# A change to a kernel

A Trainium2 kernel in Tile. Each change is traced through the code before it is run; then its result is given, and at the end why.

## The inputs

From the reference program:

~~~python
D_MODEL = 1024
BATCH = 1
SEQ = 512
DEPTH = 1
N_HEADS = 8
HEAD_DIM = 64
N_KV_GROUPS = 2
HEADS_PER_GROUP = N_HEADS // N_KV_GROUPS
ATTN_WIDTH = N_HEADS * HEAD_DIM
KV_WIDTH = N_KV_GROUPS * HEAD_DIM
CMP_BLOCK = 32
CMP_STRIDE = 16
CMP_HIDDEN = 128
SEL_BLOCK = 64
SEL_TOP = 16
WINDOW = 512
Q_CHUNK = 64
FORCE_BONUS = 1.0e4
NEG_INF = -1.0e30
CONV_CH = 512
CONV_WIDTH = 31
FFN_DIM = 2816
FFN_CONV_WIDTH = 3
NORM_EPS = 1e-6
IN_SIZES = (ATTN_WIDTH, KV_WIDTH, KV_WIDTH, KV_WIDTH, KV_WIDTH, KV_WIDTH, KV_WIDTH,
            3 * N_HEADS, 2 * CONV_CH, 2 * D_MODEL)
N_IN = sum(IN_SIZES)
DEPTH_2 = 2
GRID_W = 64
Q_BLOCK = 128
EPS = 1e-6
ROPE_THETA = 10000.0
A_HEADS = 8
A_KV_HEADS = 2
A_GROUPS = A_HEADS // A_KV_HEADS
A_Q = A_HEADS * HEAD_DIM
A_KV = A_KV_HEADS * HEAD_DIM
A_OUT = A_Q
B_HEADS = 8
B_NOPE = 64
B_ROPE = 32
B_V = 64
B_Q_LORA = 256
B_KV_LORA = 128
B_OUT = B_HEADS * B_V
C_HEADS = 16
C_KV_HEADS = 4
C_GROUPS = C_HEADS // C_KV_HEADS
WINDOW_2 = 128
def setup_inputs(seed=0):
    out = dict(first_inputs(seed))
    for name, value in second_inputs(seed + 1).items():
        if name != "x":
            out[name + "_2"] = value
    return out
def setup_inputs(seed=0):
    import zlib
    import numpy as np
    out = dict(_drawn_inputs(seed))
    spreads = {}
    factors = {'cmp_pe_k': 8.0,
     'cmp_pe_v': 2.926,
     'conv_dw_b': 3.756,
     'conv_ln_g': 2.813,
     'conv_ln_b': 7.92,
     'ffn_dw_b': 4.115,
     'norm_w_2': 8.0,
     'ada_b_2': 4.52,
     'a_q_norm_2': 8.0,
     'a_k_norm_2': 8.0,
     'b_q_lora_norm_2': 8.0,
     'b_kv_lora_norm_2': 8.0,
     'b_w_uq_2': 3.18,
     'b_w_uk_2': 3.374,
     'c_sink_2': 8.0,
     'final_norm_2': 2.842}
    for name, (base, spread) in spreads.items():
        noise = np.random.default_rng([zlib.crc32(name.encode()), seed]).standard_normal(out[name].shape)
        drawn = base * np.exp(spread * noise) if base else spread * noise
        out[name] = __import__('jax').numpy.asarray(drawn.astype(out[name].dtype))
    for name, factor in factors.items():
        out[name] = (out[name] * factor).astype(out[name].dtype)
    return out
~~~

## The kernel

This version passes the check below.

~~~python
from contextlib import ExitStack
import numpy as np
import concourse.bacc as bacc
import concourse.bass as bass
import concourse.tile as tile
from concourse import mybir
from concourse.bass_utils import run_bass_kernel_spmd
F32 = mybir.dt.float32
F32R = mybir.dt.float32r
I32 = mybir.dt.int32
AF = mybir.ActivationFunctionType
OP = mybir.AluOpType
AX = mybir.AxisListType
S = 512
D = 1024
KT = D // 128
FFN = 2816
FT = FFN // 128
EPS = 1e-6
BIG = 1e30
VEC = {}
for _name, _n in (("g1", 8), ("g2", 8), ("fg", 8), ("fn", 8), ("c", 8), ("nw", 16), ("adab", 48),
                  ("cw", 124), ("cb", 4), ("lng", 4), ("lnb", 4), ("fw", 132), ("fb", 44),
                  ("cqg", 2), ("ckvg", 1), ("pek", 16), ("pev", 16)):
    VEC[_name] = (sum(n for _, n in VEC.values()), _n)
NVEC = sum(n for _, n in VEC.values())
CST = []
for _part in ((("ident", 128), ("sl1", 8), ("sl2", 16), ("rowok", 1)),
              (("causal", 512), ("cmp", 128)),
              (("window", 384), ("axc", 256), ("axs", 256), ("rtc", 128), ("rts", 128))):
    _d = {}
    for _name, _n in _part:
        _d[_name] = (sum(n for _, n in _d.values()), _n)
    CST.append(_d)
NCST = [sum(n for _, n in d.values()) for d in CST]
def build(ctx, tc, I, out):
    nc = tc.nc
    PE, A, V, G = nc.tensor, nc.scalar, nc.vector, nc.gpsimd
    count = [0]
    pools = {}
    PSUM = bass.MemoryType.PSUM
    def pool(name, bufs, space=None):
        p = tc.tile_pool(name=name, bufs=bufs) if space is None else tc.tile_pool(name=name, bufs=bufs, space=space)
        pools[name] = ctx.enter_context(p)
    for name, bufs in (("k", 1), ("x", 8), ("h", 47), ("m", 8), ("p", 10), ("t", 6), ("wr", 2), ("wh", 4),
                       ("wl", 4), ("b", 2), ("r", 1), ("s", 8), ("z", 4)):
        pool(name, bufs)
    BANKS = (("pg", 2), ("ps", 2), ("pt", 3), ("po", 1))
    for name, bufs in BANKS:
        pool(name, bufs, PSUM)
    def new(p, shape=(128, 512), dt=F32, tag=None):
        count[0] += 1
        return pools[p].tile(list(shape), dt, tag=tag or p, name=f"{p}{count[0]}")
    def f(ap):
        return ap.bitcast(F32)
    cst = [new("k", (128, NCST[0]), tag="cst"), None, None]
    vec = new("k", (128, NVEC), tag="vec")
    row = new("k", (128, 144), tag="row")
    X = [new("x") for _ in range(KT)]
    nc.sync.dma_start(X[0], I["xT"][0:128, :])
    nc.sync.dma_start(vec[:, 0:8], I["vec"][:, 0:8])
    def cv(name, i=0, n=1):
        o = VEC[name][0] + i
        return vec[:, o:o + n]
    def cc(name, i=0, n=None):
        for t, d in zip(cst, CST):
            if name in d:
                o, m = d[name]
                return t[:, o + i:o + i + (m if n is None else n)]
    def load_constants(z):
        cst[z] = new("k", (128, max(NCST[1:])), tag="cstz")
        nc.sync.dma_start(cst[z][:, 0:NCST[z]], I[f"cst{z}"])
    ident = cc("ident")
    ones = new("k", (128, 128), tag="ones")
    V.memset(ones, 1.0)
    wpools = [[("t", "wh", "wl", G), ("t", "wh", "wl", V), ("wr", "wh", "wl", G)]]
    wcount = [0]
    def wload(src, kt, n, p=None):
        wcount[0] += 1
        pr, ph, pl, eng = wpools[0][wcount[0] % len(wpools[0])]
        if p:
            ph, pl = p
        raw = new(pr, (128, 512))
        hi = new(ph, (128, 512), F32R)
        lo = new(pl, (128, 512), F32R)
        z = kt * n
        nc.sync.dma_start(raw[:, :z], src.rearrange("p k n -> p (k n)"))
        A.activation(hi[:, :z], raw[:, :z], AF.Copy)
        eng.tensor_sub(lo[:, :z], raw[:, :z], f(hi[:, :z]))
        return [(hi[:, i * n:(i + 1) * n], lo[:, i * n:(i + 1) * n]) for i in range(kt)]
    def wsplit(src, kt, n, p=None):
        w = []
        step = max(1, 512 // n)
        for k in range(0, kt, step):
            w += wload(src[:, k:min(kt, k + step), :], min(kt, k + step) - k, n, p[k // step] if isinstance(p, list) else p)
        return w
    def mm3(ps, ls, rs, start=True, stop=True):
        n = len(ls)
        for i, ((lh, ll), (rh, rl)) in enumerate(zip(ls, rs)):
            PE.matmul(ps, ll, rh, start=start and i == 0, stop=False)
            PE.matmul(ps, lh, rl, start=False, stop=False)
            PE.matmul(ps, lh, rh, start=False, stop=stop and i == n - 1)
    gcount = [0]
    WIDE = [x for x in ("pg", "ps") for _ in range(dict(BANKS)[x])]
    WIDE = WIDE[::2] + WIDE[1::2]
    def gemm_bank():
        return new("pg")
    def wide_bank():
        gcount[0] += 1
        return new(WIDE[gcount[0] % len(WIDE)])
    def split(src, scale=None, lo_engine=None, shape=(128, 512), p="h"):
        hi = new(p, shape, F32R)
        lo = new(p, shape, F32R)
        if scale is None:
            A.activation(hi, src, AF.Copy)
            (lo_engine or V).tensor_sub(lo, src, f(hi))
        else:
            A.activation(hi, src, AF.Copy, scale=scale)
            V.scalar_tensor_tensor(lo, src, scale, f(hi), op0=OP.mult, op1=OP.subtract)
        return hi, lo
    def newton(x):
        n = x.shape[1]
        y = new("s", (128, 20))[:, :n]
        t = new("s", (128, 20))[:, :n]
        V.tensor_scalar(y.bitcast(I32), x.bitcast(I32), -0.5, float(0x5F3759DF), op0=OP.mult, op1=OP.add)
        for _ in range(3):
            V.tensor_mul(t, y, y)
            V.scalar_tensor_tensor(t, t, -0.5, x, op0=OP.mult, op1=OP.mult)
            V.scalar_tensor_tensor(y, t, 1.5, y, op0=OP.add, op1=OP.mult)
        return y
    def rsqrt(src, scale, eps):
        x = new("s", (128, 20))[:, :src.shape[1]]
        V.tensor_scalar(x, src, scale, eps, op0=OP.mult, op1=OP.add)
        return newton(x)
    def row_bcast(col, tag="ps"):
        ps = new(tag)
        for i in range(col.shape[1]):
            PE.matmul(ps[:, i * 128:(i + 1) * 128], col[:, i:i + 1].to_broadcast([128, 128]), ident,
                      start=True, stop=True)
        return ps
    def to_sbuf(ps, tag="R"):
        t = new("r", tag=tag)
        V.tensor_copy(t, ps)
        return t
    class Squares:
        def __init__(self, a=0, b=512):
            self.c = slice(a, b)
            self.acc = self.last = None
        def put(self, t):
            if self.acc is None:
                self.acc = t
            else:
                if self.last is not None:
                    if not self.own:
                        t0, self.acc = self.acc, new("z", (128, 542))[:, 0:512]
                        V.tensor_add(self.acc[:, self.c], t0[:, self.c], self.last[:, self.c])
                        self.own = True
                    else:
                        V.tensor_add(self.acc[:, self.c], self.acc[:, self.c], self.last[:, self.c])
                self.last = t
        own = False
        def add(self, src, scale=1.0):
            t = new("p")
            A.activation(t[:, self.c], src[:, self.c], AF.Square, scale=scale)
            self.put(t)
        def sums(self):
            st = new("ps")
            n = 0
            for i in range(self.c.start, self.c.stop, 128):
                PE.matmul(st[:, n:n + 1], self.acc[:, i:i + 128], ones[:, 0:1], start=True, stop=False)
                PE.matmul(st[:, n:n + 1], self.last[:, i:i + 128], ones[:, 0:1], start=False, stop=True)
                n += 1
            return st[:, 0:n]
    def stack_q(src, r0, scale):
        st = new("h", dt=F32R)
        o = 64 - r0
        A.activation(st[r0:r0 + 64], src[r0:r0 + 64], AF.Copy, scale=scale)
        V.scalar_tensor_tensor(st[o:o + 64], src[r0:r0 + 64], scale, f(st[r0:r0 + 64]),
                               op0=OP.mult, op1=OP.subtract)
        return st
    def stack_k(src, r0, n=512, dst=None):
        kh, kl = dst or (new("h", dt=F32R), new("h", dt=F32R))
        o = 64 - r0
        A.activation(kh[r0:r0 + 64, :n], src[r0:r0 + 64, :n], AF.Copy)
        V.tensor_sub(kl[r0:r0 + 64, :n], src[r0:r0 + 64, :n], f(kh[r0:r0 + 64, :n]))
        A.activation(kh[o:o + 64, :n], src[r0:r0 + 64, :n], AF.Copy)
        V.tensor_copy(kl[o:o + 64, :n], f(kl[r0:r0 + 64, :n]))
        return kh, kl
    def stack_v(src, heads, dst):
        s3 = src.rearrange("p (h d) -> p h d", d=64)
        A.activation(dst[:, :, 0:64], s3, AF.Copy)
        V.tensor_sub(dst[:, :, 64:128], s3, f(dst[:, :, 0:64]))
    def transpose_bank(parts):
        ps = new("pt")
        n = 0
        for src, o in parts:
            PE.transpose(ps[:, o:o + 128], src, ident)
            n = max(n, o + 128)
        hi = new("t", dt=F32R)
        lo = new("t", dt=F32R)
        A.activation(hi[:, :n], ps[:, :n], AF.Copy)
        V.tensor_sub(lo[:, :n], ps[:, :n], f(hi[:, :n]))
        return hi, lo
    def pv(o, v, pt, a, b, pa, start, stop):
        for z, t in enumerate(pt):
            PE.matmul(o[:, a:b], v, t[:, pa:pa + b - a], start=start and z == 0, stop=stop and z == 1)
    def o_half(o, head, dst):
        r0 = 64 * (head % 2)
        z = 64 - r0
        t = new("t")
        A.activation(t[r0:r0 + 64], o[z:z + 64], AF.Copy)
        V.tensor_add(dst[r0:r0 + 64], o[r0:r0 + 64], t[r0:r0 + 64])
    xg = []
    w0 = []
    for k in range(KT):
        if k:
            nc.sync.dma_start(X[k], I["xT"][k * 128:(k + 1) * 128, :])
        hi = new("h", dt=F32R)
        lo = new("h", dt=F32R)
        A.activation(hi, X[k], AF.Copy, scale=cv("g1", k))
        V.scalar_tensor_tensor(lo, X[k], cv("g1", k), f(hi), op0=OP.mult, op1=OP.subtract)
        xg.append((hi, lo))
        if k in (0, 2, 4, 6):
            w0 += wload(I["w_q"][k // 4][:, 2 * k % 8:2 * k % 8 + 4, :], 4, 128, ("m", "m"))
    pkv = []
    for b in range(2):
        pkv.append(gemm_bank())
        mm3(pkv[b], w0[8 * b:8 * b + 8], xg)
    total = Squares()
    for k in range(KT):
        total.add(X[k])
    nc.sync.dma_start(cst[0], I["cst0"])
    r1 = rsqrt(total.sums(), 1.0 / D, EPS)
    R1 = to_sbuf(row_bcast(r1, "pt"))
    def gemm(src, xs, kt=KT, bank=gemm_bank):
        w = wsplit(src, kt, 128)
        ps = bank()
        mm3(ps, w, xs)
        return ps
    def windows(ps, pe):
        t = new("p")
        V.tensor_mul(t, ps, R1)
        th, tl = split(t, p="p")
        Z = []
        for z in range(2):
            zh = new("h", (128, 8, 64), F32R)
            zl = new("h", (128, 8, 64), F32R)
            pz = pe[:, 8 * z:8 * z + 8]
            A.activation(zh[:, :, 63], pz, AF.Copy)
            V.tensor_sub(zl[:, :, 63], pz, f(zh[:, :, 63]))
            for zz, ss in ((zh, th), (zl, tl)):
                V.tensor_scalar(zz[:, :, 31], pz, 0.0, None, op0=OP.mult)
                for g in range(2):
                    for o in range(2):
                        dst = zz[64 * o:64 * o + 64, :, g * 32:g * 32 + 31]
                        src = f(ss[64 * g:64 * g + 64, 16 * o:16 * o + 496]).rearrange("p (n r) -> p r n", r=16)
                        src = src[:, 8 * z:8 * z + 8, :]
                        if zz is zh:
                            V.tensor_copy(dst, src)
                        else:
                            A.activation(dst, src, AF.Copy)
            Z += [(zh[:, r, :], zl[:, r, :]) for r in range(8)]
        return Z
    def compressed(Z, w1):
        hp = gemm_bank()
        for r in range(0, 16, 2):
            wcount[0] += 1
            pr, p, _, eng = wpools[0][wcount[0] % len(wpools[0])]
            raw = new(pr, (128, 2, 128))
            w = new(("wh", "wl")[r // 2 % 2], (128, 2, 256), F32R)
            nc.sync.dma_start(raw, w1[:, r:r + 2, :])
            A.activation(w[:, :, 0:128], raw, AF.Copy)
            eng.tensor_sub(w[:, :, 128:256], raw, f(w[:, :, 0:128]))
            for i in range(2):
                for z in range(2):
                    PE.matmul(hp[0:64, 0:256], Z[r + i][z], w[:, i, :], start=r + i + z == 0, stop=r + i + z == 16)
        t = new("p")
        A.activation(t[0:64, 0:256], hp[0:64, 0:256], AF.Copy)
        hp = gemm_bank()[:, 0:64]
        for z in range(2):
            PE.matmul(hp, t[0:64, z * 128:(z + 1) * 128], ident[0:64, 0:64], start=z == 0, stop=z == 1)
        pc = new("s", (128, 1))
        V.tensor_copy(pc, hp[:, 63:64])
        hid = new("p", (128, 64))
        A.activation(hid, hp, AF.Gelu_apprx_tanh, bias=pc)
        V.memset(hid[:, 31:32], 0.0)
        V.memset(hid[:, 63:64], 0.0)
        hh, hl = split(hid, shape=(128, 64), p="p")
        return hh, hl
    KB = []
    wk = [wsplit(I["w_q"][2 + b], KT, 128) for b in range(2)]
    wv = wsplit(I["w_v"], KT, 280, ("m", "h"))
    nc.sync.dma_start(vec[:, 8:NVEC], I["vec"][:, 8:NVEC])
    w2r = new("z", (128, 542))[:, 0:128]
    nc.sync.dma_start(w2r[:, 0:64], I["cmp_k_w2"])
    nc.sync.dma_start(w2r[:, 64:128], I["cmp_v_w2"])
    w2h, w2l = split(w2r, shape=(128, 128), p="z")
    w2k, w2v = [(w2h[:, i:i + 64], w2l[:, i:i + 64]) for i in (0, 64)]
    ZK = windows(pkv[0], cv("pek", 0, 16))
    ZV = windows(pkv[1], cv("pev", 0, 16))
    for b in range(2):
        ps = new("ps")
        mm3(ps, wk[b], xg)
        t = new("p")
        V.tensor_mul(t, ps, R1)
        KB.append([stack_k(t, 0), stack_k(t, 64)])
    def natural(w, xs, n, i, bank=gemm_bank):
        ps = bank()
        mm3(ps[:, 0:n], [(xh[:, i * 128:(i + 1) * 128], xl[:, i * 128:(i + 1) * 128]) for xh, xl in xs], w)
        return ps
    load_constants(1)
    nc.sync.dma_start(row, I["row"])
    VB = []
    GN = new("k", (128, 4, 24), tag="gates")
    for i in range(4):
        ps = natural(wv, xg, 280, i)
        t = new("p")
        A.activation(t[:, 0:280], ps[:, 0:280], AF.Copy, scale=r1[:, i:i + 1])
        vt = new("h", (128, 4, 128), F32R)
        stack_v(t[:, 0:256], 4, vt)
        VB.append(vt)
        A.activation(GN[:, i, :], t[:, 256:280], AF.Sigmoid)
    zs, conv = [], []
    def conv_input(c):
        pa = gemm(I["w_u"][2 * c], xg)
        ta = new("p")
        V.tensor_mul(ta, pa, R1)
        pgt = gemm(I["w_u"][2 * c + 1], xg)
        tg = new("p")
        V.tensor_mul(tg, pgt, R1)
        A.activation(tg, tg, AF.Sigmoid)
        z = new("z", (128, 542))
        V.memset(z[:, 0:30], 0.0)
        G.tensor_mul(z[:, 30:542], ta, tg)
        zs.append(z)
        y = new("h")
        A.activation(y, z[:, 0:512], AF.Identity, bias=cv("cb", c), scale=cv("cw", c * 31))
        conv.append(y)
    def query_pair(m):
        ps = gemm(I["w_q"][4 + m], xg)
        t = new("p")
        V.tensor_mul(t, ps, R1)
        return [stack_q(t, 0, 0.125), stack_q(t, 64, 0.125)]
    def group_compressed(g, q):
        bias = new("b")
        b4 = bias.rearrange("p (i h n) -> p i h n", i=4, h=4)
        for i in range(4):
            G.tensor_tensor(b4[:, i], cc("cmp", i * 32, 32).unsqueeze(1).to_broadcast([128, 4, 32]),
                            cc("sl1", 4 * g, 4).unsqueeze(2).to_broadcast([128, 4, 32]), op=OP.mult)
        p = new("p")[:, 0:512]
        p3 = p.rearrange("p (a n) -> p a n", n=32)
        for y in range(2):
            ps = new("ps")
            for i in range(2):
                for h in range(4):
                    o = i * 256 + h * 64
                    PE.matmul(ps[:, o:o + 64], q[h][:, (2 * y + i) * 128:(2 * y + i + 1) * 128], KC[:, g],
                              start=True, stop=True)
            s4 = ps.rearrange("p (a z n) -> p a z n", z=2, n=32)
            pa = p3[:, 8 * y:8 * y + 8]
            V.tensor_tensor(pa, s4[:, :, 0], bias.rearrange("p (a n) -> p a n", n=32)[:, 8 * y:8 * y + 8], op=OP.add)
            V.tensor_tensor(pa, pa, s4[:, :, 1], op=OP.add)
        mx = new("s", (128, 16))
        sm = new("s", (128, 16))
        V.tensor_reduce(out=mx, in_=p3, op=OP.max, axis=AX.X)
        V.tensor_tensor(p3, p3, mx.unsqueeze(2).to_broadcast([128, 16, 32]), op=OP.subtract)
        A.activation(p, p, AF.Exp)
        V.tensor_reduce(out=sm, in_=p3, op=OP.add, axis=AX.X)
        V.reciprocal(sm, sm)
        s3 = sm.rearrange("p (i h) -> p i h", i=4)
        V.tensor_tensor(s3, s3, GN[:, :, 12 * g:12 * g + 12:3], op=OP.mult)
        V.tensor_scalar(sm[:, 0:4], sm[:, 0:4], cc("rowok"), None, op0=OP.mult)
        G.tensor_tensor(p3, p3, sm.unsqueeze(2).to_broadcast([128, 16, 32]), op=OP.mult)
        ct = new("pt")
        for i in range(4):
            PE.transpose(ct[:, i * 128:(i + 1) * 128], p[:, i * 128:(i + 1) * 128], ident)
        return split(ct)
    QG = [query_pair(0)]
    hk = compressed(ZK, I["cmp_k_w1"])
    kp = gemm_bank()
    mm3(kp[0:64, 0:64], [w2k], [hk])
    KC = new("k", (128, 2, 2, 32), F32R, "kc")
    k3 = kp[0:64, 0:64].rearrange("p (g n) -> p g n", g=2)
    A.activation(KC[0:64, :, 0], k3, AF.Copy)
    V.tensor_sub(KC[0:64, :, 1], k3, f(KC[0:64, :, 0]))
    V.tensor_copy(KC[64:128], f(KC[0:64]))
    QG[0] += query_pair(1)
    hv = compressed(ZV, I["cmp_v_w1"])
    VC = []
    for g in range(2):
        vp = gemm_bank()
        mm3(vp[0:32, 0:64], [(hv[0][:, g * 32:g * 32 + 32], hv[1][:, g * 32:g * 32 + 32])], [w2v])
        vt = new("k", (128, 1, 128), F32R, tag=f"vc{g}")
        stack_v(vp[0:32, 0:64], 1, vt[0:32])
        for q in range(1, 4):
            V.tensor_copy(vt[32 * q:32 * q + 32], f(vt[0:32]))
        VC.append(vt)
    conv_input(0)
    def b1_scores(h, b, q, bias):
        g = h // 4
        u = [new("p"), new("p"), new("p")]
        P = [u[0][:, 0:128], u[1][:, 0:256], u[0][:, 128:512], u[2][:, 0:512]]
        for i in range(4):
            w = (i + 1) * 128
            ps = new("ps")
            for z in range(2):
                PE.matmul(ps[:, :w], q[:, i * 128:(i + 1) * 128], KB[b][g][z][:, :w], start=z == 0, stop=z == 1)
            nm = new("s", (128, 2))
            sm = new("s", (128, 2))
            p = P[i]
            V.tensor_tensor_reduce(out=p, in0=ps[:, :w], in1=bias[:, (3 - i) * 128:512], op0=OP.add, op1=OP.min,
                                   scale=-1.0, scalar=3e38, accum_out=nm[:, 0:1])
            A.activation(p, p, AF.Exp, bias=nm[:, 0:1], scale=-1.0, accum_out=sm[:, 0:1])
            V.reciprocal(sm[:, 1:2], sm[:, 0:1])
            V.tensor_mul(sm[:, 1:2], sm[:, 1:2], GN[:, i, h * 3 + 1 + b:h * 3 + 2 + b])
            G.tensor_scalar(p, p, sm[:, 1:2], 0.0, op0=OP.mult, op1=OP.add)
        return P
    def b1_values(h, b, P, o, pct, dst):
        v = 2 * b + h // 4
        pt = transpose_bank([(P[i][:, 0:128], i * 128) for i in range(4)])
        pv(o, VB[0][:, v, :], pt, 0, 512, 0, b == 0, False)
        pt = transpose_bank([(P[i][:, 128:256], (i - 1) * 128) for i in range(1, 4)] + [(P[3][:, 384:512], 384)])
        pv(o, VB[1][:, v, :], pt, 128, 512, 0, False, False)
        pv(o, VB[3][:, v, :], pt, 384, 512, 384, False, False)
        pt = transpose_bank([(P[i][:, 256:384], (i - 2) * 128) for i in (2, 3)])
        pv(o, VB[2][:, v, :], pt, 256, 512, 0, False, False)
        if b == 1:
            j = 32 * (h % 4)
            for z in range(2):
                PE.matmul(o, VC[h // 4][j:j + 32, 0, :], pct[z][j:j + 32, :], start=False, stop=z == 1)
            o_half(o, h, dst)
    wpools[0] = [("wr", "wh", "wl", G)]
    OF = []
    prev = None
    for h in range(8):
        if h in (1, 3, 5):
            conv_input((h + 1) // 2)
        if h == 2:
            QG.append(query_pair(2) + query_pair(3))
        if h % 4 == 0:
            qs = QG[h // 4]
            pct = group_compressed(h // 4, qs)
        bias = new("b")
        G.tensor_scalar(bias, cc("causal"), cc("sl1", h, 1), 0.0, op0=OP.mult, op1=OP.add)
        if h % 2 == 0:
            OF.append(new("h"))
        for b in range(2):
            P = b1_scores(h, b, qs[h % 4], bias)
            if prev:
                if prev[1] == 0:
                    o = new("po")
                b1_values(prev[0], prev[1], prev[2], o, prev[3], OF[prev[0] // 2])
            prev = (h, b, P, pct)
    b1_values(prev[0], prev[1], prev[2], o, prev[3], OF[3])
    OS = [split(t, lo_engine=G) for t in OF]
    def merge_gates(m):
        gts = []
        for b in range(2):
            ps = gemm(I["w_g"][2 * m + b], xg)
            t = new("m" if m < 4 else "h")
            V.tensor_mul(t, ps, R1)
            gts.append(t)
        return gts
    GM = []
    for m in range(7):
        GM.append(merge_gates(m))
        for t in range(1 + 30 * m // 7, 1 + 30 * (m + 1) // 7):
            for c in range(4):
                V.scalar_tensor_tensor(conv[c], zs[c][:, t:t + 512], cv("cw", c * 31 + t), conv[c],
                                       op0=OP.mult, op1=OP.add)
    total = Squares()
    for c in range(4):
        total.put(conv[c])
    mp = new("ps")
    PE.matmul(mp, ones, total.acc, start=True, stop=False)
    PE.matmul(mp, ones, total.last, start=False, stop=True)
    total = Squares()
    for c in range(4):
        V.scalar_tensor_tensor(conv[c], mp, -1.0 / 512, conv[c], op0=OP.mult, op1=OP.add)
        total.add(conv[c])
    GM += [merge_gates(m) for m in range(7, 8)]
    RV = to_sbuf(row_bcast(rsqrt(total.sums(), 1.0 / 512, EPS)), "R'")
    ZS = []
    for c in range(4):
        V.tensor_mul(conv[c], conv[c], RV)
        A.activation(conv[c], conv[c], AF.Silu, scale=cv("lng", c), bias=cv("lnb", c))
        ZS.append(split(conv[c]))
    MG = []
    for m in range(KT):
        gts = GM[m]
        w = wsplit(I["w_br"][m], 8, 128)
        for b, src in enumerate((OS, ZS)):
            A.activation(gts[b], gts[b], AF.Sigmoid)
            ps = wide_bank()
            mm3(ps, w[4 * b:4 * b + 4], src)
            V.tensor_mul(gts[b], ps, gts[b])
        V.tensor_add(gts[0], gts[0], gts[1])
        MG.append(split(gts[0]))
    wpools[0] = [("wr", "wh", "wl", G), ("t", "m", "m", G)]
    HG = []
    total = Squares()
    for m in range(KT):
        ps = gemm(I["w_o"][m], MG, bank=wide_bank)
        V.tensor_add(X[m], X[m], ps)
        HG.append(split(X[m], cv("g2", m)))
        total.add(X[m])
    R2 = to_sbuf(row_bcast(rsqrt(total.sums(), 1.0 / D, EPS), "po"), "R'")
    ca = new("k", (128, 8), tag="ca")
    A.activation(ca, cv("c", 0, 8), AF.Silu)
    MD = [new("k", (128, 24), tag=f"md{l}") for l in range(2)]
    mods = [(l, n) for l in range(2) for n in range(6)]
    pending = []
    def modulation():
        if mods:
            l, n = mods.pop(0)
            acc = new("z", (128, 542))[:, 0:512]
            for k in range(KT):
                raw = new("b") if k % 2 else new("z", (128, 542))[:, 0:512]
                nc.sync.dma_start(raw, I["ada_w"][l, k * 128:(k + 1) * 128, n * 512:(n + 1) * 512])
                if k == 0:
                    V.tensor_scalar(acc, raw, ca[:, 0:1], None, op0=OP.mult)
                else:
                    V.scalar_tensor_tensor(acc, raw, ca[:, k:k + 1], acc, op0=OP.mult, op1=OP.add)
            pending.append((l, n, acc))
    def modulation_sums():
        if pending:
            l, n, acc = pending.pop(0)
            mp = new("po")
            for c in range(4):
                PE.matmul(mp[:, c:c + 1], acc[:, c * 128:(c + 1) * 128], ones[:, 0:1], start=True, stop=True)
            V.tensor_add(MD[l][:, 4 * n:4 * n + 4], mp[:, 0:4], cv("adab", 24 * l + 4 * n, 4))
    def up(j):
        cs = []
        for b in range(2):
            m = 2 * j + b
            ps = gemm(I["w_up"][m], HG, bank=wide_bank)
            u = new("p", (128, 514))
            V.memset(u[:, 0:2], 0.0)
            V.tensor_mul(u[:, 2:514], ps, R2)
            t = new("p")
            A.activation(t, u[:, 0:512], AF.Identity, scale=cv("fw", 3 * m), bias=cv("fb", m))
            for i in (1, 2):
                V.scalar_tensor_tensor(t, u[:, i:i + 512], cv("fw", 3 * m + i), t, op0=OP.mult, op1=OP.add)
            cs.append(t)
        A.activation(cs[0], cs[0], AF.Silu)
        G.tensor_mul(cs[0], cs[0], cs[1])
        ACTV.append(split(cs[0]))
    wpools[0] = [("wr", "wh", "wl", G), ("t", "m", "m", G)]
    ACTV = []
    AHEAD = 2
    for j in range(11 + AHEAD):
        up(j)
        modulation_sums()
        if j in (1, 4, 7, 10):
            modulation()
    for m in range(KT):
        ps = gemm(I["w_dn"][m][:, 0:11, :], ACTV, 11, wide_bank)
        V.tensor_add(X[m], X[m], ps)
        modulation_sums()
        if m % 2:
            modulation()
    for j in range(11 + AHEAD, FT):
        up(j)
        modulation_sums()
        if j in (14, 17, 20):
            modulation()
    wpools[0] = [("wr", "wh", "wl", G), ("t", "wh", "wl", G)]
    for m in range(KT):
        ps = gemm(I["w_dn"][m][:, 11:18, :], ACTV[11:], 7, wide_bank)
        V.tensor_add(X[m], X[m], ps)
        modulation_sums()
        if m == 1:
            modulation()
    def by_halves(src, k0, k1, xs, evac, raw):
        ws = []
        wpools[0] = [(raw, "h", "h", G), (raw, "h", "h", V)]
        for th in range(2):
            c = slice(256 * th, 256 * th + 256)
            for m in range(KT):
                if th == 0:
                    ws.append(wsplit(src[m][:, k0:k1, :], k1 - k0, 128))
                ps = wide_bank()
                mm3(ps[:, 0:256], ws[m], [(a[:, c], b[:, c]) for a, b in xs])
                evac(th, m, ps[:, 0:256], c)
            wpools[0] = [("wr", "wh", "wl", G)]
            yield th, c
    def modulated(k, gain, shift, R, c):
        t = new("p")
        V.scalar_tensor_tensor(t[:, c], X[k][:, c], gain, R, op0=OP.mult, op1=OP.mult)
        if c.start == 0:
            H[k] = (new("h", dt=F32R), new("h", dt=F32R))
        hi, lo = H[k]
        A.activation(hi[:, c], t[:, c], AF.Identity, bias=shift)
        V.scalar_tensor_tensor(lo[:, c], t[:, c], shift, f(hi[:, c]), op0=OP.add, op1=OP.subtract)
    MOD = []
    for l in range(2):
        gn = new("k", (128, 8), tag=f"gnw{l}")
        V.scalar_tensor_tensor(gn, MD[l][:, 8:16], 1.0, cv("nw", 8 * l, 8), op0=OP.add, op1=OP.mult)
        MOD.append((MD[l], gn))
    md, gn = MOD[0]
    fgn = new("k", (128, 8), tag="fgn")
    V.tensor_mul(fgn, gn, cv("fg", 0, 8))
    H = [None] * KT
    sums = [[Squares(256 * th, 256 * th + 256) for _ in range(2)] for th in range(2)]
    def down(th, m, ps, c):
        V.tensor_add(X[m][:, c], X[m][:, c], ps)
        sums[th][0].add(X[m])
        sums[th][1].add(X[m], cv("fg", m))
    xr = []
    for th, c in by_halves(I["w_dn"], 18, 22, ACTV[18:], down, "t"):
        v = new("s", (128, 16))[:, 0:4]
        t = new("s", (128, 16))[:, 0:2]
        V.tensor_scalar(v[:, 0:2], sums[th][0].sums(), 1.0 / D, EPS, op0=OP.mult, op1=OP.add)
        V.tensor_scalar(t, v[:, 0:2], EPS, None, op0=OP.mult)
        V.scalar_tensor_tensor(v[:, 2:4], sums[th][1].sums(), 1.0 / D, t, op0=OP.mult, op1=OP.add)
        R = row_bcast(newton(v), "pt")
        for k in range(KT):
            modulated(k, fgn[:, k:k + 1], md[:, k:k + 1], R[:, 256:512], c)
        r0 = new("r", tag=("R", "R'")[th])
        A.activation(r0[:, c], R[:, 0:256], AF.Copy)
        xr.append((r0, c))
        if th == 0:
            wpools[0] = [("t", "wh", "wl", G), ("wr", "wh", "wl", V)]
            wkv = wsplit(I["w_kv"], KT, 256, ("m", "m"))
            wqa = wsplit(I["w_qa"], KT, 512, [("h", "h")] * 2 + [("z", "z")] + [("h", "h")] * 5)
    load_constants(2)
    tabs = []
    for name, go in (("q", 0), ("k", 64)):
        for tname in ("axc", "axs"):
            if tname == "axc":
                tab = new("b", (128, 2, 4, 64))
            t = tab[:, 0 if tname == "axc" else 1]
            G.tensor_tensor(t, cc(tname).rearrange("p (i d) -> p i d", d=64),
                            row[:, go:go + 64].unsqueeze(1).to_broadcast([128, 4, 64]), op=OP.mult)
            tabs.append(t)
    tqc, tqs, tkc, tks = tabs
    def rope(dst, src, ctab, stab, heads, d, nb):
        cs = new("p")[:, 0:heads * d].rearrange("p (h d) -> p h d", d=d)
        sn = new("p")[:, 0:heads * d].rearrange("p (h d) -> p h d", d=d)
        V.tensor_tensor(cs, src, ctab.unsqueeze(1).to_broadcast([128, heads, d]), op=OP.mult)
        V.tensor_tensor(sn, src, stab.unsqueeze(1).to_broadcast([128, heads, d]), op=OP.mult)
        d5, c5, s5 = [t.rearrange("p h (b z d) -> p (h b) z d", b=nb, z=2) for t in (dst, cs, sn)]
        for z in range(2):
            V.tensor_tensor(d5[:, :, z], c5[:, :, z], s5[:, :, 1 - z], op=OP.add)
    KNT = new("h", (128, 4, 2, 64))
    VA, QN, KN, CN, KR = [], [], [], [], []
    ss = new("s", (128, 40), tag="ss")
    def key_values(i):
        ps = natural(wkv, H, 256, i, wide_bank)
        vt = new("h", (128, 2, 128), F32R)
        stack_v(ps[:, 128:256], 2, vt)
        VA.append(vt)
        t = new("p")
        A.activation(t[:, 0:128], ps[:, 0:128], AF.Square, scale=0.125)
        V.tensor_reduce(out=ss[:, 10 * i + 8:10 * i + 10], in_=t[:, 0:128].rearrange("p (h d) -> p h d", d=64),
                        op=OP.add, axis=AX.X)
        kn = KNT[:, i]
        rope(kn, ps[:, 0:128].rearrange("p (h d) -> p h d", d=64), tkc[:, i, :], tks[:, i, :], 2, 64, 2)
        KN.append(kn)
    def queries(i):
        ps = natural(wqa, H, 512, i, wide_bank)
        t = new("p")
        A.activation(t, ps, AF.Square, scale=0.125)
        V.tensor_reduce(out=ss[:, 10 * i:10 * i + 8], in_=t.rearrange("p (h d) -> p h d", d=64), op=OP.add, axis=AX.X)
        qn = new("h")
        rope(qn.rearrange("p (h d) -> p h d", d=64), ps.rearrange("p (h d) -> p h d", d=64), tqc[:, i, :],
             tqs[:, i, :], 8, 64, 2)
        QN.append(qn)
    for i in range(4):
        if i % 2 == 0:
            key_values(i)
            key_values(i + 1)
        queries(i)
        if i % 2:
            rs = rsqrt(ss[:, 10 * i - 10:10 * i + 10], 1.0, EPS)
            for z in range(2):
                r = rs[:, 10 * z:10 * z + 10].unsqueeze(2)
                k3 = KN[i - 1 + z]
                V.tensor_tensor(k3, k3, r[:, 8:10].to_broadcast([128, 2, 64]), op=OP.mult)
                q3 = QN[i - 1 + z].rearrange("p (h d) -> p h d", d=64)
                V.tensor_tensor(q3, q3, r[:, 0:8].to_broadcast([128, 8, 64]), op=OP.mult)
    def latent_inputs(w, i):
        ps = natural(w, H, 416, i)
        t = new("p")
        ss = new("s", (128, 16))
        A.activation(t[:, 0:256], ps[:, 0:256], AF.Square, scale=1.0 / 16, accum_out=ss[:, 0:1])
        A.activation(t[:, 256:384], ps[:, 256:384], AF.Square, scale=128 ** -0.5, accum_out=ss[:, 1:2])
        rc = rsqrt(ss[:, 0:2], 1.0, EPS)
        cn = new("h")
        A.activation(cn[:, 0:256], ps[:, 0:256], AF.Copy, scale=rc[:, 0:1])
        A.activation(cn[:, 256:384], ps[:, 256:384], AF.Copy, scale=rc[:, 1:2])
        rope(cn[:, 384:416].unsqueeze(1), ps[:, 384:416].unsqueeze(1), cc("rtc", i * 32, 32), cc("rts", i * 32, 32),
             1, 32, 1)
        CN.append(cn)
    for r0, c in xr:
        for k in range(KT):
            G.tensor_mul(X[k][:, c], X[k][:, c], r0[:, c])
            G.tensor_scalar(X[k][:, c], X[k][:, c], cv("fg", k), 0.0, op0=OP.mult, op1=OP.add)
    wc = wsplit(I["w_c"], KT, 416, [("m", "m")] * 4 + [("h", "h")] * 3 + [("wh", "wl")])
    for i in range(4):
        latent_inputs(wc, i)
    def transposed(srcs, m=128, p="pt"):
        ps = new(p)
        for i, s in enumerate(srcs):
            PE.transpose(ps[0:m, i * 128:(i + 1) * 128], s, ident)
        return ps
    ps = transposed([kn.rearrange("p h d -> p (h d)") for kn in KN])
    KA = [stack_k(ps, 0), stack_k(ps, 64)]
    QS = []
    for m in range(4):
        ps = transposed([qn[:, m * 128:(m + 1) * 128] for qn in QN])
        QS += [stack_q(ps, 0, 0.125), stack_q(ps, 64, 0.125)]
    def dense_scores(qk):
        P = []
        for i in range(4):
            ps = new("ps")
            for z, (q, k) in enumerate(qk):
                PE.matmul(ps, q[:, i * 128:(i + 1) * 128], k, start=z == 0, stop=z == len(qk) - 1)
            nm = new("s", (128, 2))
            sm = new("s", (128, 2))
            V.reduce_max(out=nm[:, 0:1], in_=ps, axis=AX.X, negate=True)
            p = new("p")
            A.activation(p, ps, AF.Exp, bias=nm[:, 0:1], scale=1.0, accum_out=sm[:, 0:1])
            V.reciprocal(sm[:, 1:2], sm[:, 0:1])
            G.tensor_scalar(p, p, sm[:, 1:2], 0.0, op0=OP.mult, op1=OP.add)
            P.append(p)
        return P
    def dense_values(h, P, vs, dst):
        o = new("po")
        for j in range(4):
            pt = transpose_bank([(P[i][:, j * 128:(j + 1) * 128], i * 128) for i in range(4)])
            pv(o, vs[j], pt, 0, 512, 0, j == 0, j == 3)
        o_half(o, h, dst)
    def gate_tile(src):
        ps = gemm(src, H)
        t = new("m")
        A.activation(t, ps, AF.Silu)
        return t
    CQ, CK, KRP, QB, VM, WK = [], [], [], {}, [], []
    def latent_operands():
        for k in range(2):
            CQ.append(split(transposed([c[:, k * 128:(k + 1) * 128] for c in CN]), cv("cqg", k)))
        CK.append(split(transposed([c[:, 256:384] for c in CN]), cv("ckvg")))
        ps = transposed([c[:, 384:416] for c in CN], 32)
        KRP.extend([new("h", dt=F32R), new("h", dt=F32R)])
        A.activation(KRP[0][64:96], ps[0:32], AF.Copy)
        V.tensor_sub(KRP[1][64:96], ps[0:32], f(KRP[0][64:96]))
    def latent_queries(z):
        w = wsplit(I["w_uq"][z], 2, 384)
        for i in range(4):
            ps = gemm_bank()
            mm3(ps[:, 0:384], [(qh[:, i * 128:(i + 1) * 128], ql[:, i * 128:(i + 1) * 128]) for qh, ql in CQ], w)
            p3 = ps[:, 0:384].rearrange("p (h d) -> p h d", d=96)
            t = new("h", (128, 4, 96))
            A.activation(t[:, :, 0:64], p3[:, :, 0:64], AF.Copy)
            rope(t[:, :, 64:96], p3[:, :, 64:96], cc("rtc", i * 32, 32), cc("rts", i * 32, 32), 4, 32, 1)
            QB[z, i] = t
    def latent_values():
        w = wsplit(I["w_uv"], 1, 512)
        ch, cl = CK[0]
        for i in range(4):
            ps = gemm_bank()
            mm3(ps, [(ch[:, i * 128:(i + 1) * 128], cl[:, i * 128:(i + 1) * 128])], w)
            vs = []
            for z in range(2):
                vt = new("h", (128, 4, 128), F32R)
                stack_v(ps[:, z * 256:(z + 1) * 256], 4, vt)
                vs.append(vt)
            VM.append(vs)
        WK.append(wsplit(I["w_uk"], 1, 512)[0])
    GT = [None] * 8
    OC = []
    def dense_output(h, P, vs):
        if h % 2 == 0:
            OC.append(new("z", (128, 542))[:, 0:512])
        dst = OC[-1]
        dense_values(h, P, vs, dst)
        if h % 2:
            G.tensor_mul(dst, dst, GT[(h + 8 * (len(OC) > 4)) // 2])
            OC[-1] = split(dst, lo_engine=G)
    sc = 96 ** -0.5
    kpair = []
    def latent_scores(h):
        if h % 2 == 0:
            ps = gemm_bank()
            o = (h // 2) * 128
            mm3(ps, [(WK[0][0][:, o:o + 128], WK[0][1][:, o:o + 128])], CK)
            for r0 in (0, 64):
                kh = new("h", dt=F32R)
                kl = new("h", dt=F32R)
                A.activation(kh[0:64], ps[r0:r0 + 64], AF.Copy)
                V.tensor_sub(kl[0:64], ps[r0:r0 + 64], f(kh[0:64]))
                V.tensor_copy(kh[64:96], f(KRP[0][64:96]))
                V.tensor_copy(kl[64:96], f(KRP[1][64:96]))
                kpair.append((kh, kl))
        kh, kl = kpair.pop(0)
        ps = transposed([QB[h // 4, i][:, h % 4, :] for i in range(4)], 96)
        qh = new("h", dt=F32R)
        ql = new("h", dt=F32R)
        A.activation(qh[0:96], ps[0:96], AF.Copy, scale=sc)
        V.scalar_tensor_tensor(ql[0:96], ps[0:96], sc, f(qh[0:96]), op0=OP.mult, op1=OP.subtract)
        return dense_scores([(ql[0:96], kh[0:96]), (qh[0:96], kl[0:96]), (qh[0:96], kh[0:96])])
    def first_half(src, m):
        ps = gemm(src[m][:, 0:4, :], OC[0:4], 4)
        V.scalar_tensor_tensor(X[m], ps, md[:, 16 + m:17 + m], X[m], op0=OP.mult, op1=OP.add)
    def extra(todo):
        for x in todo.split():
            if x[0] == "g":
                GT[int(x[1])] = gate_tile(I["w_gt"][int(x[1])])
            elif x == "O":
                latent_operands()
            elif x[0] == "Q":
                latent_queries(int(x[1]))
            elif x == "V":
                latent_values()
    P = dense_scores([(QS[0], KA[0][0]), (QS[0], KA[0][1])])
    for h, todo in enumerate(("g0 g1", "g2", "g3 O", "g4", "Q0", "V", "g5", "g6")):
        g2 = (h + 1) // 4
        Pn = dense_scores([(QS[h + 1], KA[g2][0]), (QS[h + 1], KA[g2][1])]) if h < 7 else latent_scores(0)
        extra(todo)
        dense_output(h, P, [v[:, h // 4, :] for v in VA])
        P = Pn
    for h in range(8):
        Pn = latent_scores(h + 1) if h < 7 else None
        dense_output(h, P, [v[h // 4][:, h % 4, :] for v in VM])
        P = Pn
        extra(("g7", "Q1", "", "", "", "", "", "")[h])
        first_half(I["w_eo"], h)
    sums = [Squares(0, 256), Squares(256, 512)]
    def attn_out(th, m, ps, c):
        V.scalar_tensor_tensor(X[m][:, c], ps, md[:, 16 + m:17 + m], X[m][:, c], op0=OP.mult, op1=OP.add)
        sums[th].add(X[m])
    H = [None] * KT
    for th, c in by_halves(I["w_eo"], 4, 8, OC[4:], attn_out, "m"):
        R = row_bcast(rsqrt(sums[th].sums(), 1.0 / D, EPS), "pt")
        for k in range(KT):
            modulated(k, MOD[1][1][:, k:k + 1], MOD[1][0][:, k:k + 1], R[:, 0:256], c)
    md = MOD[1][0]
    VO = []
    wov = wsplit(I["w_ov"], KT, 256, ("m", "m"))
    for i in range(4):
        ps = natural(wov, H, 256, i, wide_bank)
        vt = new("h", (128, 4, 128), F32R)
        stack_v(ps[:, 0:256], 4, vt)
        VO.append(vt)
    KO = []
    for m in range(2):
        ps = gemm(I["w_ok"][m], H)
        KO += [stack_k(ps, 0), stack_k(ps, 64)]
    qpair = []
    def window_scores(h):
        if h % 2 == 0:
            ps = gemm(I["w_oq"][h // 2], H)
            qpair.extend([stack_q(ps, 0, 0.125), stack_q(ps, 64, 0.125)])
        q = qpair.pop(0)
        kv = KO[h // 4]
        bias = new("b")
        G.tensor_scalar(bias[:, 0:384], cc("window"), cc("sl2", h, 1), 0.0, op0=OP.mult, op1=OP.add)
        nm = new("s", (128, 4), tag="wnm")
        sm = new("s", (128, 4), tag="wsm")
        sk = new("s", (128, 4), tag="wsk")
        u = [new("p"), new("p"), new("p")]
        P = [u[0][:, 0:256], u[1][:, 0:384], u[2][:, 0:384], u[0][:, 256:512]]
        for i in range(4):
            a, b = max(0, i - 1) * 128, min(4, i + 2) * 128
            w = b - a
            ps = new("ps")
            for z in range(2):
                PE.matmul(ps[:, :w], q[:, i * 128:(i + 1) * 128], kv[z][:, a:b], start=z == 0, stop=z == 1)
            o = 128 if i == 0 else 0
            p = P[i]
            V.tensor_tensor_reduce(out=p, in0=ps[:, :w], in1=bias[:, o:o + w], op0=OP.add, op1=OP.min,
                                   scale=-1.0, scalar=3e38, accum_out=nm[:, i:i + 1])
            V.tensor_scalar(nm[:, i:i + 1], nm[:, i:i + 1], nsink[:, h:h + 1], None, op0=OP.min)
            A.activation(p, p, AF.Exp, bias=nm[:, i:i + 1], scale=-1.0, accum_out=sm[:, i:i + 1])
        A.activation(sk, nm, AF.Exp, bias=row[:, 128 + h:129 + h], scale=1.0)
        V.tensor_add(sm, sm, sk)
        V.reciprocal(sm, sm)
        for i in range(4):
            G.tensor_scalar(P[i], P[i], sm[:, i:i + 1], 0.0, op0=OP.mult, op1=OP.add)
        return P
    def window_values(h, P, dst):
        o = new("po")
        def blk(i, j):
            c = (j - max(0, i - 1)) * 128
            return P[i][:, c:c + 128]
        def v(j):
            return VO[j][:, h // 4, :]
        pt = transpose_bank([(blk(0, 0), 0), (blk(1, 0), 128), (blk(2, 3), 256), (blk(3, 3), 384)])
        pv(o, v(0), pt, 0, 256, 0, True, False)
        pv(o, v(3), pt, 256, 512, 256, False, False)
        pt = transpose_bank([(blk(i, 1), i * 128) for i in range(3)])
        pv(o, v(1), pt, 0, 384, 0, False, False)
        pt = transpose_bank([(blk(i, 2), (i - 1) * 128) for i in range(1, 4)])
        pv(o, v(2), pt, 128, 512, 0, False, True)
        o_half(o, h, dst)
    nsink = new("k", (128, 16), tag="nsink")
    V.tensor_scalar(nsink, row[:, 128:144], -1.0, None, op0=OP.mult)
    OC = []
    P = window_scores(0)
    for h in range(16):
        Pn = window_scores(h + 1) if h < 15 else None
        if h % 2 == 0:
            dst = new("z", (128, 542))[:, 0:512]
            gt = gate_tile(I["w_og"][h // 2])
        window_values(h, P, dst)
        if h % 2:
            G.tensor_mul(dst, dst, gt)
            OC.append(split(dst, lo_engine=G))
        P = Pn
        if h >= 8:
            first_half(I["w_oo"], h - 8)
    sums = [Squares(0, 256), Squares(256, 512)]
    for th, c in by_halves(I["w_oo"], 4, 8, OC[4:], attn_out, "m"):
        R = row_bcast(rsqrt(sums[th].sums(), 1.0 / D, EPS), "pt")
        for m in range(KT):
            V.scalar_tensor_tensor(X[m][:, c], X[m][:, c], cv("fn", m), R[:, 0:256], op0=OP.mult, op1=OP.mult)
            nc.sync.dma_start(out[m * 128:(m + 1) * 128, c], X[m][:, c])
def _cols(v):
    return v.reshape(-1, 128).T
def _kxn(w):
    k, n = w.shape
    return w.reshape(k // 128, 128, n).transpose(1, 0, 2)
def _mtiles(w):
    k, n = w.shape
    return w.reshape(k // 128, 128, n // 128, 128).transpose(2, 1, 0, 3)
def _constants():
    c = {}
    p = np.arange(128)
    c["ident"] = np.eye(128)
    c["sl1"] = np.tile(2.0 ** (-8.0 * np.arange(1, 9) / 8), (128, 1))
    c["sl2"] = np.tile(2.0 ** (-8.0 * np.arange(1, 17) / 16), (128, 1))
    dist = 384 + p[:, None] - np.arange(512)[None, :]
    c["causal"] = np.where(dist >= 0, -dist, -BIG)
    rel = np.arange(384)[None, :] - 128 - p[:, None]
    c["window"] = np.where(np.abs(rel) <= 128, -np.abs(rel), -BIG)
    t = np.arange(4)[None, :, None] * 128 + p[:, None, None]
    n = np.arange(32)[None, None, :]
    dist = t - (16 * n + 31)
    c["cmp"] = np.where((dist >= 0) & (n < 31), -dist, -BIG).reshape(128, 128)
    c["rowok"] = (p >= 31)[:, None]
    tok = np.arange(4)[None, :] * 128 + p[:, None]
    inv = np.float32(10000.0) ** (-np.arange(0, 32, 2, dtype=np.float32) / np.float32(32))
    def table(pos):
        ang = pos.astype(np.float32)[:, :, None] * inv.astype(np.float32)
        return np.cos(ang), np.sin(ang)
    cr, sr = table(tok // 64)
    co, so = table(tok % 64)
    ct, st = table(tok)
    c["axc"] = np.concatenate([cr, cr, co, co], -1).reshape(128, 256)
    c["axs"] = np.concatenate([sr, -sr, so, -so], -1).reshape(128, 256)
    c["rtc"] = np.concatenate([ct, ct], -1).reshape(128, 128)
    c["rts"] = np.concatenate([st, -st], -1).reshape(128, 128)
    return [np.concatenate([np.asarray(c[k], np.float32) for k in d], 1) for d in CST]
def _arrays(a):
    w = a["w_in"][0]
    q, kc, vc, ks, vs, kw, vw, gn, ua, ug, ga, gb = np.split(
        w, [512, 640, 768, 896, 1024, 1152, 1280, 1304, 1816, 2328, 3352], axis=1)
    r = {}
    def weave(x, y):
        x, y = _mtiles(x), _mtiles(y)
        return np.stack([x, y], 1).reshape((-1,) + x.shape[1:])
    r["xT"] = a["x"][0].T
    r["w_u"] = weave(ua, ug)
    r["w_q"] = _mtiles(np.concatenate([kc, vc, ks, kw, q], 1))
    r["w_v"] = _kxn(np.concatenate([vs, vw, gn], 1))
    r["w_g"] = weave(ga, gb)
    for n in "kv":
        w1 = a[f"cmp_{n}_w1"][0].reshape(2, 16, 64, 128)
        r[f"cmp_{n}_w1"] = w1.transpose(0, 2, 1, 3).reshape(128, 16, 128)
        r[f"cmp_{n}_w2"] = a[f"cmp_{n}_w2"][0]
    r["w_br"] = np.concatenate([_mtiles(a["w_attn_br"][0]), _mtiles(a["w_conv_br"][0])], 2)
    r["w_o"] = _mtiles(a["w_out"][0])
    up = a["ffn_w_up"][0]
    r["w_up"] = weave(up[:, :FFN], up[:, FFN:])
    r["w_dn"] = _mtiles(a["ffn_w_down"][0])
    r["ada_w"] = a["ada_w_2"]
    e = a["even_w_in_2"][0]
    qa, ka, va, gga, cq, ckv, kr, ggb = np.split(e, [512, 640, 768, 1280, 1536, 1664, 1696], axis=1)
    r["w_kv"] = _kxn(np.concatenate([ka, va], 1))
    r["w_c"] = _kxn(np.concatenate([cq, ckv, kr], 1))
    r["w_qa"] = _kxn(qa)
    r["w_gt"] = _mtiles(np.concatenate([gga, ggb], 1))
    uq = a["b_w_uq_2"][0]
    r["w_uq"] = np.stack([_kxn(uq[:, :384]), _kxn(uq[:, 384:])])
    r["w_uk"] = a["b_w_uk_2"][0].reshape(128, 1, 512)
    r["w_uv"] = a["b_w_uv_2"][0].reshape(128, 1, 512)
    r["w_eo"] = _mtiles(a["even_w_out_2"][0])
    o = a["odd_w_in_2"][0]
    r["w_oq"] = _mtiles(o[:, :1024])
    r["w_ok"] = _mtiles(o[:, 1024:1280])
    r["w_ov"] = _kxn(o[:, 1280:1536])
    r["w_og"] = _mtiles(o[:, 1536:])
    r["w_oo"] = _mtiles(a["odd_w_out_2"][0])
    def woven(x):
        x = x.reshape(2, FT, 128, -1)
        return x.transpose(2, 1, 0, 3).reshape(128, -1)
    def pe(x):
        return x.reshape(2, 16, 64).transpose(0, 2, 1).reshape(128, 16)
    v = {
        "g1": _cols(a["norm1_g"][0]), "g2": _cols(a["norm2_g"][0]), "fg": _cols(a["final_g"]),
        "fn": _cols(a["final_norm_2"]), "c": _cols(a["c_2"][0]),
        "nw": np.concatenate([_cols(x) for x in a["norm_w_2"]], 1),
        "adab": np.concatenate([_cols(x) for x in a["ada_b_2"]], 1),
        "cw": a["conv_dw_w"][0].T.reshape(4, 128, 31).transpose(1, 0, 2).reshape(128, 124),
        "cb": _cols(a["conv_dw_b"][0]), "lng": _cols(a["conv_ln_g"][0]), "lnb": _cols(a["conv_ln_b"][0]),
        "fw": woven(a["ffn_dw_w"][0].T), "fb": woven(a["ffn_dw_b"][0]),
        "cqg": _cols(a["b_q_lora_norm_2"][0]), "ckvg": _cols(a["b_kv_lora_norm_2"][0]),
        "pek": pe(a["cmp_pe_k"][0]), "pev": pe(a["cmp_pe_v"][0]),
    }
    r["vec"] = np.concatenate([v[k] for k in VEC], 1)
    rows = np.concatenate([a["a_q_norm_2"][0], a["a_k_norm_2"][0], a["c_sink_2"][0]])
    r["row"] = np.broadcast_to(rows[None, :], (128, 144))
    for z, x in enumerate(_constants()):
        r[f"cst{z}"] = x
    return {k: np.ascontiguousarray(x) for k, x in r.items()}
def kernel(**inputs):
    arrays = _arrays({k: np.asarray(v) for k, v in inputs.items()})
    nc = bacc.Bacc("TRN2", target_bir_lowering=False, num_devices=1)
    I = {}
    for name, x in arrays.items():
        I[name] = nc.dram_tensor(name, x.shape, mybir.dt.from_np(x.dtype), kind="ExternalInput").ap()
    out = nc.dram_tensor("out", (D, S), F32, kind="ExternalOutput").ap()
    with tile.TileContext(nc) as tc, ExitStack() as ctx:
        build(ctx, tc, I, out)
    r = run_bass_kernel_spmd(nc, [arrays], core_ids=[0])
    return np.ascontiguousarray(r.results[0]["out"].T)[None]
~~~

## The check

Each version is built for the chip and then run in the instruction-level simulator with its race detector on. The run must end, and the outputs must be finite and agree with the reference within bounds. A version can fail by a data race, a semaphore race, a deadlock, NaN or inf, wrong values, a read of memory that it has not written, or a refusal by the build. The simulator fills memory that was never written with NaN and refuses most reads of bytes that still belong to an earlier tile. Tile gives a tile its slot at its first write; tiles of one tag take their slots in the order in which the code first writes them, while other ready work may be reordered; a deadlock over slots is found when the kernel is built. The race detector takes semaphore waits and drains, with what follows from them, as order. Queue order serves between TensorE's matmuls and transposes, except in the row-tile case below; on another engine it does not order a compute instruction's write after an earlier compute instruction's read, whatever the distance. It also counts as data races, when nothing orders them, two engines on one PSUM bank and 32-partition quadrant, reads included; two matmuls from different row tiles of one tiling mode into one bank and quadrant; and two Pool instructions in which different Q7 cores both read or both write the same 16 partitions, the cores being counted from each operand's start partition. A wait on an engine's compute instruction covers its earlier compute instructions. Most reads of SBUF or PSUM bytes last written under another tensor's name are refused, padding included.

## Change 1, to the kernel above

~~~diff
--- before.py
+++ after.py
@@ -42,7 +42,7 @@
     def pool(name, bufs, space=None):
         p = tc.tile_pool(name=name, bufs=bufs) if space is None else tc.tile_pool(name=name, bufs=bufs, space=space)
         pools[name] = ctx.enter_context(p)
-    for name, bufs in (("k", 1), ("x", 8), ("h", 47), ("m", 8), ("p", 10), ("t", 6), ("wr", 2), ("wh", 4),
+    for name, bufs in (("k", 1), ("x", 8), ("h", 47), ("m", 7), ("p", 11), ("t", 6), ("wr", 2), ("wh", 4),
                        ("wl", 4), ("b", 2), ("r", 1), ("s", 8), ("z", 4)):
         pool(name, bufs)
     BANKS = (("pg", 2), ("ps", 2), ("pt", 3), ("po", 1))
~~~

### Trace

1. The single hunk alters one pool line: pool "m" goes from 8 slots to 7, and pool "p" from 10 to 11. Tag "m" serves `w0`, `wv`, the merge gates for m < 4, the hi and lo weights of the `("t", "m", "m", G)` entries of `wpools`, the later `("m", "m")` weight splits, `gate_tile`, and the raw tiles of `by_halves` for `w_eo` and `w_oo`. Tag "p" serves work tiles up to (128, 514) fp32. No PSUM bank count, index or shape changes.

2. Space. An m slot is 512*4 = 2048 bytes; a p slot is 514*4 = 2056, or 2080 if rounded up to 32. Does the trade overflow? Rounding each tile to 32 bytes for the new version:
   - k: 640+4608+1824+576+512+384+512+1024+32+192+64+32+64 = 10464.
   - x 16384, h 96256, m 7*2048 = 14336, p 11*2080 = 22880, t 12288.
   - wr 4096, wh 8192, wl 8192, b 4096, r (R and R') 4096.
   - s: 8*96 + 8*160 + 3*8*32 = 2816. z: 4*2176 = 8704.
   
   The total is 212800 bytes, against about 208 KiB. The growth is 32 bytes, so it still fits by this count.

3. Extra p slot. It only adds a buffer, and first writes still happen in code order. `u`, `P`, `t` and `hid` name tiles, never slot numbers, so nothing depends on 10.

4. First users of m: `w0 += wload(..., 4, 128, ("m", "m"))` at k = 0, 2, 4, 6. Each takes a hi and a lo, so 8 tiles. With 7 slots the eighth, the lo of load 4, needs one of the seven back, for example the first hi. Is that hi freed without the eighth? Its readers are the matmuls of `mm3(pkv[0], w0[0:8], xg)` for k-tiles 0 to 3. They need only loads 1 and 2 and `xg`, which is held in h. They can run, the slot returns, and the eighth is written before pkv[1] needs it. This place only slows down.

5. Next user: `wv = wsplit(I["w_v"], KT, 280, ("m", "h"))`. Here `step = max(1, 512 // n)` = 512 // 280 = 1, so the loop makes 8 calls of `wload`. The argument is a tuple, not a list, so each call gets `ph = "m"`, `pl = "h"`. That makes 8 hi tiles in m, one per k-tile. After the w0 tiles are gone, hi 0 to hi 6 take the 7 slots. Hi 7 is first written by `A.activation(hi[:, :z], raw[:, :z], AF.Copy)` and needs one of them released.

6. When is hi 0 released? Its readers are in `for i in range(4): ps = natural(wv, xg, 280, i)`. Each trip runs mm3 over all eight pairs, so hi 0 is read at trips i = 0, 1, 2 and 3, and the last reader is trip 3. The same holds for hi 1 to hi 6.
   
   Could trip 3's k = 0 matmuls run before trip 0 is complete? `natural` uses `gemm_bank`, tag pg with 2 banks. Trip 0 takes one bank and trip 1 the other. Trip 2 needs a bank whose tile has been read by `A.activation(t[:, 0:280], ps[:, 0:280], AF.Copy, scale=r1[:, i:i + 1])`. That read of trip 0 comes after its k = 7 matmuls, which read hi 7. Trip 3 has to follow trip 2's first write in tag order.

7. The cycle closes: hi 7 waits for a slot among hi 0..6; all of them wait for trip 3; trip 3 waits for pg banks held by trips 0 and 1; trip 0 waits for hi 7. Can reordering break it? The earlier pg tiles pkv[0] and pkv[1] can at best both be free, leaving two banks for four trips. Only the hi write could give way, and it is what trip 0 needs. With 8 slots all hi tiles fit, and trip 0 finishes.

8. Later m users, briefly. The merge gates for m = 0..3 make 8 tiles; the eighth write could be deferred until GM[0] is consumed, since one pg bank stays usable and MG[0] does not need GM[3]. `wkv` has step 2, so 4 loads with hi and lo in m, 8 tiles, and `natural(wkv, H, 256, i, wide_bank)` reads all in each of four trips, a similar squeeze. `wc` puts four hi/lo pairs in m, again 8, all needed in each trip of `latent_inputs` on two pg banks. `wov` repeats the wkv count.

9. Weighing. Step 7 is certain on every schedule, since tag order and two pg banks leave no escape, and it comes before any output. Space does not refuse the build by step 2. The forecast is a slot deadlock at the eighth hi tile of `wv`, found while the kernel is built; `wc` would meet another.

Verdict before the run: it deadlocks (chance of passing: 2 in 100).

### Result

The version deadlocked.

~~~text
DeadlockException: Deadlock detected!
Tile m92_355 (needed by I-358, InstActivation from kernel.py::88) is waiting for a slot of tag 'm' of pool 'm' (bufs=7); all of that tag's slots are held by m71_313, m74_319, m77_325, m80_331, m83_337, m86_343, m89_349.
Tile z435_1764 (needed by I-1765, InstMemset from kernel.py::333) is waiting for a slot of tag 'z' of pool 'z' (bufs=4); all of that tag's slots are held by z225_1015, z294_1269, z95_364, z96_365.
Tile b296_1274 (needed by I-1275, InstTensorScalarPtr from kernel.py::444) is waiting for a slot of tag 'b' of pool 'b' (bufs=2); all of that tag's slots are held by b227_1020, b236_1067.
Tile k1917_8078 (needed by I-8079, InstDMACopy from kernel.py::72) is waiting for a slot of tag 'cstz' of pool 'k' (bufs=1); all of that tag's slots are held by k123_514.
Tile wr183_829 (needed by I-831, InstDMACopy from kernel.py::271) is waiting for a slot of tag 'wr' of pool 'wr' (bufs=2); all of that tag's slots are held by wr156_724, wr162_751.
Tile wl159_734 (needed by I-736, InstActivation from kernel.py::272) is waiting for a slot of tag 'wl' of pool 'wl' (bufs=4); all of that tag's slots are held by wl139_644, wl142_650, wl151_698, wl155_716.
Tile wh157_725 (needed by I-727, InstActivation from kernel.py::272) is waiting for a slot of tag 'wh' of pool 'wh' (bufs=4); all of that tag's slots are held by wh138_643, wh141_649, wh149_689, wh153_707.
Tile t187_847 (needed by I-849, InstDMACopy from kernel.py::271) is waiting for a slot of tag 't' of pool 't' (bufs=6); all of that tag's slots are held by t158_733, t160_742, t172_783, t175_789, t185_838, t91_354.
Tile pg131_580 (needed by I-581, InstMatmult from kernel.py::100) is waiting for a slot of tag 'pg' of pool 'pg' (bufs=2); all of that tag's slots are held by pg125_518, pg128_549.
If the tiles on a line above must be live at the same time, raise bufs= for their tag or give some of them another tag.
  line 1024, in kernel: with tile.TileContext(nc) as tc, ExitStack() as ctx:
~~~

## Trying a fix

Steps 5 to 7 found it: m92_355 is the eighth `wv` hi tile; the seven holders m71_313 to m89_349 await trip 3 of `natural`. Each eight-tile m set needs one tile elsewhere; the slot added to p suits `wv`, gates, `wkv`, `wc` and `wov`.

~~~diff
--- before.py
+++ after.py
@@ -290,5 +290,5 @@
     KB = []
     wk = [wsplit(I["w_q"][2 + b], KT, 128) for b in range(2)]
-    wv = wsplit(I["w_v"], KT, 280, ("m", "h"))
+    wv = wsplit(I["w_v"], KT, 280, [("m", "h")] * 7 + [("p", "h")])
     nc.sync.dma_start(vec[:, 8:NVEC], I["vec"][:, 8:NVEC])
     w2r = new("z", (128, 542))[:, 0:128]
@@ -458,5 +458,5 @@
         for b in range(2):
             ps = gemm(I["w_g"][2 * m + b], xg)
-            t = new("m" if m < 4 else "h")
+            t = new("h" if m > 3 else "p" if 2 * m + b == 7 else "m")
             V.tensor_mul(t, ps, R1)
             gts.append(t)
@@ -622,5 +622,5 @@
         if th == 0:
             wpools[0] = [("t", "wh", "wl", G), ("wr", "wh", "wl", V)]
-            wkv = wsplit(I["w_kv"], KT, 256, ("m", "m"))
+            wkv = wsplit(I["w_kv"], KT, 256, [("m", "m")] * 3 + [("m", "p")])
             wqa = wsplit(I["w_qa"], KT, 512, [("h", "h")] * 2 + [("z", "z")] + [("h", "h")] * 5)
     load_constants(2)
@@ -697,5 +697,5 @@
             G.tensor_mul(X[k][:, c], X[k][:, c], r0[:, c])
             G.tensor_scalar(X[k][:, c], X[k][:, c], cv("fg", k), 0.0, op0=OP.mult, op1=OP.add)
-    wc = wsplit(I["w_c"], KT, 416, [("m", "m")] * 4 + [("h", "h")] * 3 + [("wh", "wl")])
+    wc = wsplit(I["w_c"], KT, 416, [("m", "m")] * 3 + [("m", "p")] + [("h", "h")] * 3 + [("wh", "wl")])
     for i in range(4):
         latent_inputs(wc, i)
@@ -838,5 +838,5 @@
     md = MOD[1][0]
     VO = []
-    wov = wsplit(I["w_ov"], KT, 256, ("m", "m"))
+    wov = wsplit(I["w_ov"], KT, 256, [("m", "m")] * 3 + [("m", "p")])
     for i in range(4):
         ps = natural(wov, H, 256, i, wide_bank)
~~~

Every long-lived m set now has seven tiles and one in p, never two such p tiles in code order, so other work keeps ten p slots as before. A 512-column tile fits the 514-column slot, and no pool grows. `w0` still has eight but can release its first. Remaining risks are the 212800-byte total, close to the limit of about 208 KiB, and p tiles now waiting behind weight loads in tag order; both seem small. Chance of passing: 88 in 100.

The patched version passed the check.

The run confirms that the patch cures the fault: the build no longer deadlocks and the check passes, though it was not run on a chip. The 7 and 11 stay; during each moved tile's life, p has ten slots for other work. "Each eight-tile m set needs one tile elsewhere" is too wide: `w0` keeps eight and passes. The gates, `wkv`, `wc` and `wov` hunks were not tested alone, so their need is unproven.

## Why change 1 failed

The rule comes from the message: a first write needs a slot of its tag, and here all are held by tiles that cannot be released before that write. What decides the case is that all eight hi tiles of `wv` are read in each of four trips, with only two pg banks to run ahead in. The same lines stood in the original passing kernel, protected by its eight m slots.

On a chip. The build stops while the instructions are being ordered, so no program exists and nothing reaches a chip.

The trace in hindsight. The forecast was right. Steps 5 to 7 decided it and hold: the message names that eighth tile and the two held pg banks.

Step 2 recounts to 212800 bytes, growth 32. The patched version changes no pool, so its pass supports that space was no obstacle. It bears out step 3 too, since it keeps 11 p slots. Step 4 is supported as well: the patched version leaves `w0` with eight m tiles on seven slots and passes.

The squeezes in step 8 were not run. The `wc` one has the same shape, eight m tiles read in each trip over two pg banks; the patched version does not have it, since one of those tiles is now in p. Whether the merge gates, `wkv` and `wov` could live with seven slots and no moved tile stays open.

To carry over. When a change lowers a pool's slot count, count for each set of tiles in that tag how many must be live together, and compare that with the new slot count. Where a loop reads the whole set in every trip and the set is larger than the slots, compare the number of trips with the PSUM banks those trips rotate through: they show how far later trips can run ahead to release a tile.
